# A change to a kernel

A Trainium2 kernel in raw Bass. Each change is traced through the code before it is run; then its result is given, and at the end why.

## The inputs

From the reference program:

~~~python
D_MODEL = 2048
BATCH = 1
SEQ = 256
DEPTH = 2
DEC_BATCH = 8
DEC_SEQ = 1
PAST_LEN = 1024
PAGE_SIZE = 128
CONV_CH = 1024
CONV_WIDTH = 31
CONV_STATE = CONV_WIDTH - 1
MLA_HEADS = 8
QK_NOPE = 128
QK_ROPE = 64
V_DIM = 128
MLA_WIDTH = MLA_HEADS * V_DIM
Q_LORA = 512
KV_LORA = 256
MLA_SCALE = (QK_NOPE + QK_ROPE) ** -0.5
ROPE_BASE = 10000.0
Q_BLOCK = 128
MIX_WIDTH = CONV_CH + MLA_WIDTH
IN_SPLITS = (CONV_CH, CONV_CH, CONV_CH, Q_LORA, KV_LORA, QK_ROPE, MLA_WIDTH)
IN_COLS = 3 * CONV_CH + Q_LORA + KV_LORA + QK_ROPE + MLA_WIDTH
N_MEM = 256
MEM_HEADS = 4
MEM_HEAD_DIM = 128
MEM_WIDTH = MEM_HEADS * MEM_HEAD_DIM
MEM_SCALE = MEM_HEAD_DIM ** -0.5
EPS = 1e-6
kernel_name = "hymba_conformer_mla_memxattn_step"
~~~

The reference program's inputs, by name, type and shape:

~~~text
x_prompt: float32 [1, 256, 2048]
x_sample: float32 [8, 1, 2048]
mem_prompt: float32 [1, 256, 2048]
cache_kv_latent: float32 [80, 2, 128, 256]
cache_k_rope: float32 [80, 2, 128, 64]
state_conv: float32 [8, 2, 30, 1024]
cache_mem_k: float32 [8, 2, 256, 4, 128]
cache_mem_v: float32 [8, 2, 256, 4, 128]
page_table: int32 [8, 8]
norm_mix_pre: float32 [2, 2048]
w_in: float32 [2, 2048, 4928]
conv_w: float32 [2, 31, 1024]
conv_b: float32 [2, 1024]
conv_ln_g: float32 [2, 1024]
conv_ln_b: float32 [2, 1024]
q_norm_g: float32 [2, 512]
w_uq: float32 [2, 512, 8, 192]
kv_norm_g: float32 [2, 256]
w_uk: float32 [2, 256, 8, 128]
w_uv: float32 [2, 256, 8, 128]
w_out: float32 [2, 2048, 2048]
norm_mix_post: float32 [2, 2048]
norm_x_pre: float32 [2, 2048]
norm_mem: float32 [2, 2048]
w_xq: float32 [2, 2048, 4, 128]
w_mk: float32 [2, 2048, 4, 128]
w_mv: float32 [2, 2048, 4, 128]
w_xo: float32 [2, 4, 128, 2048]
norm_x_post: float32 [2, 2048]
~~~

## The kernel

This version passes the check below. Parts that the changes do not touch are left out, as marked.

~~~python
import numpy as np
import concourse.bass as bass
from concourse import mybir
F32 = mybir.dt.float32
F32R = mybir.dt.float32r
I32 = mybir.dt.int32
ALU = mybir.AluOpType
ACT = mybir.ActivationFunctionType
AX = mybir.AxisListType.X
ds = bass.ds
P = 128
D = 2048
KC = D // P
TP = 256
NB = 8
T = TP + NB
# ... lines 17 to 19 left out
CONV_CH, CW = 1024, 31
CS = CW - 1
CC = CONV_CH // P
H, DN, DR, DV = 8, 128, 64, 128
QL, KVL = 512, 256
SCALE = float((DN + DR) ** -0.5)
NM, MH, MD = 256, 4, 128
# ... lines 27 to 34 left out
G_MIX, G_POST, G_XPRE, G_MEM, G_XPOST, C_B, LN_G, LN_B, G_Q, G_KV = 0, 16, 32, 48, 64, 80, 88, 96, 104, 108
NPAR = 110
NU = 72
NG = 84
U_KPE, U_HEAD, U_MK, U_OUT, U_MV, U_XQ, U_XO = 6, 8, 40, 44, 60, 64, 68
NST = 2
# ... lines 41 to 43 left out
        self.sem, self.n, self.first = nc.alloc_semaphore(name), n, first
    def at(self, l, k):
        return l * self.n + (k + self.first)
class Chain:
    def __init__(self, nc, eng, name, n):
        self.eng, self.sem, self.n, self.k, self.l = eng, nc.alloc_semaphore(name), n, 0, 0
# ... lines 50 to 60 left out
def build(nc, A, O):
# ... lines 62 to 64 left out
    whi = sb("whi", [P, 2, D], F32R)
    wlo = sb("wlo", [P, 2, D], F32R)
    stage = sb("stage", [P, NST, D])
# ... lines 68 to 70 left out
    epsv = sb("epsv", [P, 1])
# ... lines 72 to 78 left out
    cwall = sb("cwall", [P, L, CC * CW])
# ... lines 80 to 82 left out
    rowq = sb("rowq", [P, 8])
# ... lines 84 to 96 left out
    ABYTES = KC * T * 4
    BASE = (nc.sbuf_base + 31) // 32 * 32
    def at(name, shape, off, dt=F32):
        n = int(np.prod(shape[1:])) * 4
        assert BASE + off + n <= nc.sbuf_usable_end, (name, BASE + off + n - nc.sbuf_usable_end)
        return nc.alloc_sbuf_tensor_at(name, shape, dt, offset=BASE + off)
    A0, A1, B0, B1, W = 0, ABYTES, 2 * ABYTES, 3 * ABYTES, 4 * ABYTES
    M = W + 42016
    HALF = ABYTES // 2
    Ahi = at("Ahi", [P, KC, T], A0, F32R)
    Alo = at("Alo", [P, KC, T], A1, F32R)
    Bhi = at("Bhi", [P, KC, T], B0, F32R)
    Blo = at("Blo", [P, KC, T], B1, F32R)
    xN = at("xN", [P, 2, D], B0)
    xsN = at("xsN", [NB, D], B1)
# ... lines 112 to 118 stand in the diff
    ysN = at("ysN", [NB, D], A0 + 16384)
    convY = at("convY", [P, CC, T], B0)
    sgc = at("sgc", [P, CC, T], B1)
    sqq = at("sqq", [P, 6, T], B0 + HALF)
    kvO = at("kvO", [P, 2, KVL], B0 + HALF + 6 * T * 4)
    ctxN = at("ctxN", [120, 2, CONV_CH], B1 + HALF)
# ... lines 125 to 142 left out
    wukT = [at(f"wukT{g}", [P, 256], o) for g, o in enumerate((W + 36960, W + 24256, B1 + 15 * T * 4, B0 + 15 * T * 4))]
# ... lines 144 to 160 left out
    mkT = at("mkT", [P, MH, NM], M + 12800)
# ... lines 162 to 164 left out
    HFX = [at(f"HFX{e}", [P, CC, T], (B0, B1)[e]) for e in range(2)]
# ... lines 166 to 168 left out
    mvN = at("mvN", [P, 2, MH, MD], W + 29440)
    mvT = at("mvT", [P, 2, NM], W + 33536)
    mkN = at("mkN", [P, 2, 2, MD], W + 35584)
    qX = at("qX", [P, MH, T], W + 16896)
    R = 96 + NB
    KTO = (W + 21120, W + 25216, M + 4096, M + 8192, A0, A0 + 4096, A0 + 8192, A0 + 12288)
    Kt = [at(f"Kt{b}", [P, 2, MH * MD], KTO[b]) for b in range(NB)]
    KTs = [at(f"KTs{e}", [P, MH, NM], A0 + 16384 + 4096 * e) for e in range(2)]
    sX = [at(f"sX{e}", [P, 2, NM], A0 + 24576 + 2048 * e) for e in range(2)]
    pX = [at(f"pX{e}", [P, 2, TP], A0 + 28672 + 2048 * e) for e in range(2)]
    Vt = [at(f"Vt{b}", [P, 2, MH * MD], (B0, B1)[b // 3] + MH * T * 4 + 4096 * (b % 3)) for b in range(6)]
    Vt += [at("Vt6", [P, 2, MH * MD], M), Kt[4]]
    qm = at("qm", [P, MH, NB, NB], W)
    pm = at("pm", [P, 2, MH, NB, NB], W + 4352)
    dX = at("dX", [R, NM], W + 8192)
    doX = at("doX", [R, MD], W + 9216)
    XOhi = at("XOhi", [P, MH, T], B0, F32R)
    XOlo = at("XOlo", [P, MH, T], B1, F32R)
# ... lines 187 to 194 left out
    def S(name):
        return nc.alloc_semaphore(name)
# ... lines 197 to 202 left out
    stage_full = [S(f"stage_full{s}") for s in range(NST)]
    split_hi = C("split_hi", NU, NST)
    split_lo = C("split_lo", NU, NST)
# ... lines 206 to 212 stand in the diff
    row_sq, row_r, row_diag = S("row_sq"), S("row_r"), S("row_diag")
    mem_sq, mem_scl, taps_mm, taps_ev = S("mem_sq"), S("mem_scl"), S("taps_mm"), S("taps_ev")
    sq_rdy = C("sq_rdy", 8, -4, natural=True)
    stat = C("stat", 8, 0, natural=True)
# ... lines 217 to 226 left out
    ctx_load, wuvD_load, wu_load = S("ctx_load"), S("wuvD_load"), S("wu_load")
# ... lines 228 to 238 left out
    cp_load = [[S(f"cp_load{hf}_{e}") for e in range(3)] for hf in range(2)]
# ... lines 240 to 252 left out
    km_load = [S(f"km_load{e}") for e in range(4)]
    vm_load = S("vm_load")
    m_zero = C("m_zero", 1)
    xs_mm, xm_rdy, xex, xp_rdy, xT_mm, xT_ev, xv_mm, xv_ev = (
        C(n, MH) for n in ("xs_mm", "xm_rdy", "xex", "xp_rdy", "xT_mm", "xT_ev", "xv_mm", "xv_ev"))
# ... lines 258 to 261 left out
    xo_hi, xo_lo = C("xo_hi", MH + 1), C("xo_lo", 1)
    fin_mm, fin_act, fin_dve = S("fin_mm"), S("fin_act"), S("fin_dve")
    st_lat, st_conv, st_y, st_shift = S("st_lat"), S("st_conv"), S("st_y"), S("st_shift")
    st_mk = [S("st_mk0"), S("st_mk1")]
    passed = S("passed")
    def wait_apart(eng, sem, value):
        eng.wait_ge(sem, value)
        eng.sem_inc(passed, 1)
    def bc(ap, shape):
        return ap.to_broadcast(shape)
    w_in = A["w_in"].rearrange("l (k p) n -> p (l k) n", p=P)
    w_out = A["w_out"].rearrange("l (k p) n -> p (l k) n", p=P)
    w_xq = A["w_xq"].rearrange("l (k p) h e -> p (l k) (h e)", p=P)
    w_mk = A["w_mk"].rearrange("l (k p) h e -> p (l k) (h e)", p=P)
    w_mv = A["w_mv"].rearrange("l (k p) h e -> p (l k) (h e)", p=P)
    w_xo = A["w_xo"].rearrange("l h e d -> e (l h) d")
    w_uq = A["w_uq"].rearrange("l (k p) h e -> p (l k) (h e)", p=P)
    w_uk = A["w_uk"].rearrange("l (k p) h e -> p (l k) (h e)", p=P)
    w_uv = A["w_uv"].rearrange("l (k p) h e -> p (l k) (h e)", p=P)
    lat_d = A["cache_kv_latent"].rearrange("g l t r -> t (g l) r")
    kr_d = A["cache_k_rope"].rearrange("g l t r -> t (g l) r")
    mk_d = A["cache_mem_k"].rearrange("b l (t p) h e -> p (b l t) (h e)", p=P)
    mv_d = A["cache_mem_v"].rearrange("b l (t p) h e -> p (b l t) (h e)", p=P)
# ... lines 285 to 292 left out
    state_d = A["state_conv"].rearrange("b l s c -> b (l s) c")
    state_s = A["state_conv"].rearrange("b l s c -> s (b l) c")
    def load_pages(eng, l, n, hf):
# ... lines 296 to 302 left out
        elif n == 1:
            eng.wait_ge(kv_mm.sem, kv_mm.at(l, H))
            wait_apart(eng, conv_done.sem, conv_done.at(l, H))
        elif n == 2:
# ... lines 307 to 328 left out
    head_units += [(COL_G, H - 1), (COL_GM, H - 1)]
    block = nc.Block()
    ctx = block.__enter__()
    @block.sync
# ... lines 333 to 339 stand in the diff
        def load_first(j):
            sp.dma_start(stage[:, j, :].rearrange("p (k n) -> p k n", n=P), w_in[:, 0:KC, COL_KV + P * j:COL_KV + P * (j + 1)]
                         ).then_inc(stage_full[j], 16)
        load_x(0)
        sp.dma_start(xsN[:, :], A["x_sample"].rearrange("b s d -> (b s) d")).then_inc(mem_load, 16)
# ... lines 345 to 349 left out
        for c in credited:
            sp.sem_inc(c.sem, c.first)
        def load(l, u, s, dst, src):
            sp.wait_ge(split_hi.sem, split_hi.at(l, u - NST + 1))
            sp.wait_ge(split_lo.sem, split_lo.at(l, u - NST + 1))
            sp.dma_start(dst, src).then_inc(stage_full[s], 16)
        def block_of(s, n=P):
            return stage[:, s, 0:KC * n].rearrange("p (k n) -> p k n", n=n)
        for l in range(L):
            for j in range(6):
                col = COL_KV + P * j if j < 2 else COL_Q + P * (j - 2)
                if l or j >= NST:
                    load(l, j, j % NST, block_of(j % NST), w_in[:, ds(l * KC, KC), col:col + P])
            for j in range(2):
                dst = stage[:, j, 0:8 * DR].rearrange("p (k n) -> p k n", n=DR)
# ... lines 365 to 381 stand in the diff
            load_pages(sp, l, 2, 0)
            load_pages(sp, l, 3, 0)
            load_mk(3)
            load_pages(sp, l, 4, 0)
            load_pages(sp, l, 5, 0)
            load_out(0)
            load_pages(sp, l, 6, 0)
            load_out(1)
            load_pages(sp, l, 7, 0)
            load_out(2)
            load_out(3)
            sp.dma_start(O["convs"][:, l, 0:CS - 1, :], A["state_conv"][:, l, 1:CS, :]).then_inc(st_shift, 16)
            with sp.Fori(0, 3) as i:
# ... lines 395 to 399 left out
            for j in range(4):
                load(l, U_XQ + j, j % NST, block_of(j % NST), w_xq[:, ds(l * KC, KC), P * j:P * (j + 1)])
            for j in range(4):
                load(l, U_XO + j, j % NST, stage[:, j % NST, :].rearrange("p (k n) -> p k n", n=512),
                     w_xo[:, ds(l * MH, MH), 512 * j:512 * (j + 1)])
        y_d = O["yp"].rearrange("a (t p) d -> p (a t) d", p=P)
        for i in range(8):
            q, t = i // 2, i % 2
            sp.wait_ge(fin_dve, 9 + i + (2 if i >= 2 else 0))
            sp.dma_start(y_d[:, t, 512 * q:512 * q + 512], yR[t][:, 512 * q:512 * q + 512]).then_inc(st_y, 16)
        sp.wait_ge(fin_act, 4)
        sp.dma_start(O["ys"].rearrange("b s d -> (b s) d"), ysN[:, :]).then_inc(st_y, 16)
        sp.wait_ge(st_y, 16 * 9)
        sp.wait_ge(st_shift, 16 * L)
    @block.gpsimd
    def _(pool):
        pool.wait_ge(setup_done, 1)
        for b in range(NB):
            q, j = b // 4, b % 4
            pool.dma_start(dmask[32 * j:32 * j + NB, q * NB:(q + 1) * NB],
                           A["c_dmask"][32 * (j % 2):32 * (j % 2) + NB, (b // 2) * NB:(b // 2 + 1) * NB]
                           ).then_inc(const_load, 16)
        pool.dma_start(ptab[:, :], A["page_table"].rearrange("(a b) g -> a (b g)", a=1)).then_inc(const_load, 16)
        for l in range(L):
            wait_apart(pool, unit_done.sem, unit_done.at(l, 2))
# ... lines 425 to 439 left out
            wait_apart(pool, unit_done.sem, unit_done.at(l, 4 if l else 5))
            if l == 0:
                for e in range(L):
                    pool.dma_start(cwN[e][:, :], A["conv_w"][e]).then_inc(taps_load, 16)
                for t, n in ((cosT, "c_cos"), (sinT, "c_sin"), (cmask, "c_mask")):
                    pool.dma_start(t[:, :], A[n]).then_inc(const_load, 16)
                pool.wait_ge(const_load, 16 * 12)
            load_up(0, 0)
# ... lines 448 to 457 stand in the diff
            wait_apart(pool, ut_ev.sem, ut_ev.at(l, 2))
            pool.dma_start(convp_d[:, ds(l, 1), :].rearrange("s a c -> s (a c)"), uT[0:CS, :]).then_inc(st_conv, 16)
            pool.dma_start(convs_d[:, ds(l * CS + CS - 1, 1), :].rearrange("b a c -> b (a c)"), uT[CS:CS + NB, :]
# ... lines 461 to 471 left out
            def store_rows(s):
                wait_apart(pool, mt_ev.sem, mt_ev.at(l, s + 1))
                if s < MH:
                    pool.dma_start(mkp_d[:, ds(l * 2, 2), s * MD:(s + 1) * MD], mkN[:, s % 2, :, :]).then_inc(st_mk[s % 2], 16)
                else:
                    h = s - MH
                    pool.dma_start(mvp_d[:, ds(l * 2, 2), h * MD:(h + 1) * MD], mvN[:, :, h, :]).then_inc(st_mk[s % 2], 16)
# ... lines 479 to 481 left out
                pool.dma_start(Vt[b][:, :, :], mv_d[:, ds(l * 2 + b * 2 * L, 2), :]).then_inc(vm_load, 16)
            wait_apart(pool, stat.sem, stat.at(l, 6))
            for s in range(2 * MH - 1):
# ... lines 485 to 494 stand in the diff
            nc.gpsimd.memset(pm[:, :, :, :, :], 0.0)
            nc.gpsimd.memset(qm[:, :, :, :], 0.0).then_inc(m_zero.sem, 1)
            wait_apart(pool, kT_mm.sem, kT_mm.at(l, 1))
# ... lines 498 to 506 left out
    def _(pe):
        mm, tr = nc.tensor.matmul, nc.tensor.transpose
        pe.wait_ge(ident_load, 16)
# ... lines 510 to 518 left out
        pe.wait_ge(mem_load, 16)
# ... lines 520 to 541 left out
        def row_factors():
# ... lines 543 to 545 left out
            mm(ST[:, TP:T], ones[0:NB, :], diag[0:NB, TP:T], start=True, stop=True).then_inc(stat.sem, 1)
        def tap_columns():
            pe.wait_ge(taps_load, 16 * L)
            for l in range(L):
                for c in range(CC):
                    o = (l * CC + c) * CW
                    last = tr(U[1][:, o:o + CW], cwN[l][:, c * P:(c + 1) * P], ident[0:CW, 0:CW])
            last.then_inc(taps_mm, 1)
        for l in range(L):
            def unit(u, n, hi, lo, ready=None):
# ... lines 556 to 560 left out
                for k in range(KC):
                    if ready is not None and k % 4 == 0:
                        ready(k // 4)
                    w = slice(k * P, (k + 1) * P)
                    mm(bk[:, 0:cols], whi[:, s, w], hi[:, k, :], start=(k == 0), stop=False)
                    mm(bk[:, 0:cols], whi[:, s, w], lo[:, k, :], start=False, stop=False)
                    last = mm(bk[:, 0:cols], wlo[:, s, w], hi[:, k, :], start=False, stop=(k == KC - 1))
                last.then_inc(unit_done.sem, 1)
            def part(u, n, hi, lo, k0, k1, bk=None, ready=False):
# ... lines 570 to 575 left out
                for k in range(k0, k1):
                    w = slice(k * P, (k + 1) * P)
                    o = bk[:, 0:hi.shape[2]]
                    mm(o, whi[:, s, w], hi[:, k, :], start=(k == 0), stop=False)
                    mm(o, whi[:, s, w], lo[:, k, :], start=False, stop=False)
                    last = mm(o, wlo[:, s, w], hi[:, k, :], start=False, stop=(k == KC - 1))
                if k1 == KC:
                    last.then_inc(unit_done.sem, 1)
            def sums(n, tiles, prev, waits):
# ... lines 585 to 588 left out
                last.then_inc(stat.sem, 1)
# ... lines 590 to 593 left out
            def combine(n, r):
                pe.wait_ge(part_ev.sem, part_ev.at(l, r))
                mm(ST[:, 0:T], ones[:, :], sqs[:, :], start=True, stop=True).then_inc(stat.sem, 1)
# ... lines 597 to 624 left out
            def rope_keys(j):
                pe.wait_ge(split_lo.sem, split_lo.at(l, U_KPE + j + 1))
                for k in range(8):
                    w = slice(k * P, (k + 1) * P)
                    mm(HE[:, 0:T], whi[:, j, w], Ahi[:, 8 * j + k, :], start=(j + k == 0), stop=False)
                    last = mm(HE[:, 0:T], whi[:, j, w], Alo[:, 8 * j + k, :], start=False, stop=(j == 1 and k == 7))
                last.then_inc(unit_done.sem, 1)
# ... lines 632 to 681 left out
            def head_scores(h):
# ... lines 683 to 688 left out
                r = slice(DR * e, DR * e + DR)
# ... lines 690 to 714 left out
            if l == 0:
                pe.wait_ge(taps_ev, 1)
# ... lines 717 to 729 left out
            def keys(n, k):
# ... lines 731 to 736 left out
                elif n:
                    kt_wait(pe, l, n - 1, 3 + k)
                elif k:
# ... lines 740 to 750 left out
            def scores(n):
# ... lines 752 to 757 left out
                for c in range(3):
                    for j in range(4):
                        r = slice(DR * (j % 2), DR * (j % 2) + DR)
# ... lines 761 to 940 left out
            def mem_rows(s):
                src = mkT[:, s, :] if s < MH else mvT[:, s % 2, :]
                pe.wait_ge(u_evac.sem, u_evac.at(l, U_MK + s + 1 if s < MH else U_MV + s - MH + 1))
# ... lines 944 to 971 left out
            def x_scores(h):
                pe.wait_ge(u_evac.sem, u_evac.at(l, U_XQ + h + 1))
# ... lines 974 to 997 left out
            def y_keys(b):
                pe.wait_ge(km_load[b // 2], l * 32 + 32)
                if b == 0:
                    pe.wait_ge(u_evac.sem, u_evac.at(l, U_XO))
                elif b == 4:
                    pe.wait_ge(xex.sem, xex.at(l, MH))
# ... lines 1004 to 1060 left out
            for b in range(NB):
                for t in range(2):
                    for h in range(MH):
# ... lines 1064 to 1076 left out
            for j in range(4):
                pe.wait_ge(split_lo.sem, split_lo.at(l, U_XO + j + 1))
                for q in range(4):
                    bl = 4 * j + q
                    pe.wait_ge(u_evac.sem, u_evac.at(l, U_XO + bl - 1))
                    for k in range(MH):
                        w = slice(k * 512 + q * P, k * 512 + (q + 1) * P)
# ... lines 1084 to 1086 left out
                        last = mm(o, wlo[:, j % 2, w], XOhi[:, k, :], start=False, stop=(k == MH - 1))
                    last.then_inc(unit_done.sem if q == 3 else xo_mm.sem, 1)
# ... lines 1089 to 1092 left out
        def y_turn(i):
            q, t = i // 2, i % 2
            pe.wait_ge(u_evac.sem, u_evac.at(L - 1, U_XO + 4 * q + 4))
            if i < 5:
                pe.wait_ge(fin_dve, (6, 7, 8, 4, 5)[i])
            elif i == 7:
# ... lines 1099 to 1112 left out
        mm(ST[:, 2:2 + NB], ones[:, :], sqt[:, 3, TP:T], start=False, stop=True).then_inc(stat.sem, 1)
# ... lines 1114 to 1124 left out
    def _(act):
        A_ = nc.scalar.activation
        def copy(out, in_, scale=1.0):
            return A_(out, in_, ACT.Copy, scale=scale)
# ... lines 1129 to 1132 left out
        for name, r, n in (("norm_mix_pre", G_MIX, 16), ("norm_mix_post", G_POST, 16), ("norm_x_pre", G_XPRE, 16),
                           ("norm_mem", G_MEM, 16), ("norm_x_post", G_XPOST, 16), ("conv_b", C_B, 8),
                           ("conv_ln_g", LN_G, 8), ("conv_ln_b", LN_B, 8), ("q_norm_g", G_Q, 4), ("kv_norm_g", G_KV, 2)):
            act.dma_start(prow[r:r + n, :, :], A[name].rearrange("l (c p) -> c l p", p=P)
# ... lines 1137 to 1141 left out
        copy(sm[:, 13:14], epsv[:, 0:1])
        def row_squares(t):
# ... lines 1144 to 1146 left out
            else:
                act.wait_ge(mem_load, 16)
            if t:
                act.wait_ge(row_sq, t)
            src, r = (xN[:, t, :], P) if t < 2 else (xsN[:, :], NB)
            A_(junk[0:r, :], src, ACT.Square, accum_out=rowq[0:r, t:t + 1]).then_inc(row_sq, 1)
        def root(stat_k, l, n, scale):
            act.wait_ge(stat.sem, stat_k)
            act.wait_ge(rsq.sem, n)
            A_(stdS[:, :], ST[:, 0:T], ACT.Sqrt, scale=scale, bias=epsv[:, 0:1]).then_inc(std.sem, 1)
        def scaled_root(l, r, scale):
            act.wait_ge(sv_rdy.sem, sv_rdy.at(l, r))
            A_(stdS[:, :], stdS[:, :], ACT.Sqrt, scale=scale, bias=epsv[:, 0:1]).then_inc(std.sem, 1)
        def partial(l, r):
            act.wait_ge(part_mm.sem, part_mm.at(l, r))
            act.wait_ge(stat.sem, stat.at(l, (0, 2, 3, 4, 6)[r - 1]))
            copy(sqs[:, :], ST[:, 0:T]).then_inc(part_ev.sem, 1)
        for l in range(L):
            def hi(u, par2, part=None, half=None, ll=l, first=None):
                s = par2 % 2
                if half != 1:
                    act.wait_ge(stage_full[s], ll * (16 * NU // NST) + (u * (16 // NST) + (16 - s * (16 // NST))))
                    act.wait_ge(unit_done.sem, unit_done.at(ll, u - 1))
                if half is not None:
                    w = slice(half * D // 2, (half + 1) * D // 2)
# ... lines 1172 to 1176 left out
                elif part is None:
# ... lines 1178 to 1181 left out
                ins.then_inc(split_hi.sem, 1)
            def step(u, n):
                act.wait_ge(unit_done.sem, unit_done.at(l, u + 1))
# ... lines 1185 to 1189 left out
            def normed_upper(q):
                act.wait_ge(hf_rdy.sem, hf_rdy.at(l, q + 1))
                act.wait_ge(unit_done.sem, unit_done.at(l, U_KPE + q // 2 + 1))
# ... lines 1193 to 1213 left out
            else:
                for q in range(4):
                    act.wait_ge(x_upd.sem, x_upd.at(l, q - 3))
                    raw_upper(0, q, Ahi, G_MIX, par)
                    A_(yg[:, 4 * q:4 * q + 4, :], xT[:, 4 * q:4 * q + 4, :], ACT.Square).then_inc(sq_rdy.sem, 1)
                    if q == 1:
                        hi(1, 1)
            for j in range(6):
# ... lines 1222 to 1228 left out
                if l == 0 and j == 0:
                    act.wait_ge(row_sq, 2)
                A_(sqq[:, j, :], U[j % 2][:, 0:T], ACT.Square).then_inc(u_evac.sem, 2 if j == 5 else 1)
                if l == 0 and j == 0:
                    row_squares(2)
                    act.wait_ge(row_sq, 3)
                    A_(rowq[:, 4:7], rowq[:, 0:3], ACT.Sqrt, scale=1.0 / D, bias=epsv[:, 0:1]).then_inc(row_sq, 1)
                if l == 0 and j == 1:
                    act.wait_ge(stat.sem, stat.at(0, 1))
                    copy(rsx[:, :], ST[:, 0:T]).then_inc(std.sem, 1)
                if l and j == 0:
                    partial(l, 1)
                    root(stat.at(l, 1), l, rsq.at(l, 0), 1.0 / (32 * D))
# ... lines 1242 to 1261 left out
            def up_copies(h):
# ... lines 1263 to 1265 left out
                elif h == 3:
# ... lines 1267 to 1279 left out
            def glu_halves(u, h, n):
# ... lines 1281 to 1283 left out
                else:
                    A_(tb[:, :], U[1][:, 0:T], ACT.Tanh, scale=0.5).then_inc(u_evac.sem, 1)
            def gate_halves(h, n):
# ... lines 1287 to 1290 left out
                A_(tg[:, :], U[n][:, 0:T], ACT.Tanh, scale=0.5)
                copy(g2[:, :], U[n][:, 0:T], 0.5).then_inc(u_evac.sem, 1)
            def head_exps(h):
                act.wait_ge(m_rdy.sem, m_rdy.at(l, 2 * h + 1))
                A_(sS[:, 0:P], sS[:, 0:P], ACT.Exp, scale=SCALE, bias=sm[:, 2:3], accum_out=sm[:, 4:5])
                A_(sS[:, P:384], sS[:, P:384], ACT.Exp, scale=SCALE, bias=sm[:, 3:4], accum_out=sm[:, 5:6]
# ... lines 1297 to 1309 left out
            hi(U_HEAD + 2, 0)
            glu_halves(U_HEAD, 0, 0)
            scaled_root(l, 2, 1.0 / (32 * QL))
            for q in range(4):
# ... lines 1314 to 1329 stand in the diff
            for h in range(H - 1):
                u = U_HEAD + 2 + 4 * h
                step(u, 0)
# ... lines 1333 to 1338 stand in the diff
                head_exps(h)
                head_norms(h)
                step(u + 2, 2)
                hi(u + 4, 0)
# ... lines 1343 to 1358 left out
            def d_exp(n):
# ... lines 1360 to 1362 left out
                ins = A_(sD[:, 0:KEYS], HC[:, 0:KEYS], ACT.Exp, scale=SCALE, bias=smD[:, e, 2:3], accum_out=smD[:, e, 3:4])
                if g == 0:
                    ins = A_(sD[:, KEYS:KEYS + NB], sD[:, KEYS:KEYS + NB], ACT.Exp, scale=SCALE, bias=smD[:, e, 2:3],
                             accum_out=smD[:, e, 4:5])
                ins.then_inc(dex.sem, 1)
            def d_alpha(n):
                if n % 4:
                    e = n % 2
                    A_(smD[:, e, 5:6], smD[:, 1 - e, 6:7], ACT.Exp, scale=SCALE, bias=smD[:, e, 2:3])
            def mem_upper(r):
                act.wait_ge(mn_mm.sem, mn_mm.at(l, r + 1))
                for c in range(2):
                    k = 2 * r + c
                    A_(Ahi[:, k, 0:NM], U[r % 2][:, c * NM:(c + 1) * NM], ACT.Copy,
                       scale=par[:, G_MEM + k:G_MEM + k + 1]).then_inc(mn_hi.sem, 1)
            def ln_scale(c):
                A_(lnS[c][:, :], convY[:, c, :], ACT.Tanh, scale=lnh[:, c:c + 1], bias=lnh[:, 8 + c:9 + c])
                A_(convY[:, c, :], convY[:, c, :], ACT.Identity, scale=lnh[:, c:c + 1], bias=lnh[:, 8 + c:9 + c]
# ... lines 1381 to 1390 left out
            def squares(half):
# ... lines 1392 to 1395 left out
                A_(lnq[half][:, :, :], convY[:, 4 * half:4 * half + 4, :], ACT.Square).then_inc(ycsq.sem, 1)
# ... lines 1397 to 1444 left out
            root(stat.at(l, 5), l, rsq.at(l, 3), 1.0 / (32 * CONV_CH))
# ... lines 1446 to 1499 left out
            def root_table(n):
                act.wait_ge(std.sem, std.at(l, n))
                A_(sm[:, 12:13], epsv[:, 0:1], ACT.Sqrt)
# ... lines 1503 to 1505 left out
            def block_out(half, m, gain):
# ... lines 1507 to 1509 left out
                if m == 15:
                    A_(sqt[:, 3, :], bk, ACT.Square).then_inc(sq_last.sem, 1)
                    copy(yg[:, m, :], bk, par[:, gain + m:gain + m + 1]).then_inc(u_evac.sem, 1)
                else:
                    copy(yg[:, m, :], bk, par[:, gain + m:gain + m + 1])
                    A_(sqt[:, m % 4, :], bk, ACT.Square).then_inc(u_evac.sem, 1)
            for m in range(16):
# ... lines 1517 to 1520 left out
                elif m < 15:
# ... lines 1522 to 1524 left out
            def mem_out(s):
                act.wait_ge(mt_mm.sem, mt_mm.at(l, s + 1))
                if 2 <= s < MH:
                    act.wait_ge(st_mk[s % 2], l * 64 + 16)
                dst = mkN[:, s % 2, :, :] if s < MH else mvN[:, :, s - MH, :]
                copy(dst, (HC, HE)[s % 2][:, 0:NM].rearrange("p (t n) -> p t n", n=MD)).then_inc(mt_ev.sem, 1)
            root(stat.at(l, 6), l, rsq.at(l, 4), 1.0 / D)
            for s in range(4):
                step(U_MV + s, s)
                if s >= 2:
                    act.wait_ge(mt_mm.sem, mt_mm.at(l, MH + s - 1))
# ... lines 1536 to 1542 left out
                A_(yg[:, 4 * s:4 * s + 4, :], xT[:, 4 * s:4 * s + 4, :], ACT.Square).then_inc(sq_rdy.sem, 1)
# ... lines 1544 to 1547 left out
            def x_probs(h):
# ... lines 1549 to 1551 left out
                for t in range(2):
                    ins = A_(sX[h % 2][:, t, :], (HA, HB)[h % 2][:, t * NM:(t + 1) * NM], ACT.Exp, scale=MSCALE,
                             bias=sm[:, 2 + t:3 + t], accum_out=sm[:, 4 + t:5 + t])
# ... lines 1555 to 1563 left out
            for h in range(MH):
                step(U_XQ + h, h)
                if h == 0:
                    partial(l, 5)
                if h < 3:
                    hi(U_XQ + h + 2, h)
                if h == 0:
                    root(stat.at(l, 7), l, rsq.at(l, 5), 1.0 / (32 * D))
# ... lines 1572 to 1592 left out
            for b in range(3, NB):
                y_keys(b)
                if b == 4:
                    hi(U_XO + 1, 1)
            x_move(3)
            act.wait_ge(ym_rdy.sem, ym_rdy.at(l, 1))
            A_(dX[:, :], ST[0:R, 0:NM], ACT.Exp, scale=MSCALE, bias=sm[0:R, 8:9], accum_out=sm[0:R, 9:10]
# ... lines 1600 to 1607 left out
            for bl in range(16):
                j, q = bl // 4, bl % 4
                if q == 3:
                    step(U_XO + j, j)
# ... lines 1612 to 1614 left out
                if bl in (3, 7):
                    hi(U_XO + j + 2, j, half=0)
                if bl in (4, 8):
                    hi(U_XO + j + 1, j - 1, half=1)
# ... lines 1619 to 1622 left out
            if l < L - 1:
                root(stat.at(l, 8), l, rsq.at(l, 6), 1.0 / D)
        act.wait_ge(stat.sem, stat.at(L - 1, 8))
        act.wait_ge(rsq.sem, rsq.at(L - 1, 6))
        A_(stdS[:, 0:2 + NB], ST[:, 0:2 + NB], ACT.Sqrt, scale=1.0 / D, bias=epsv[:, 0:1]).then_inc(std.sem, 1)
# ... lines 1628 to 1631 left out
    def _(dve):
# ... lines 1633 to 1635 left out
        V.memset(epsv[:, :], EPS)
        V.memset(rowq[:, :], 1.0)
        V.memset(dmask[:, :], 0.0)
        V.memset(uext[:, 0:CS], 0.0).then_inc(setup_done, 1)
        dve.wait_ge(ident_load, 16)
# ... lines 1641 to 1646 left out
        for l in range(L):
            ch.l, ch.k = l, 0
            def lo(u, par2, part=None, ll=l):
                s = par2 % 2
                dve.wait_ge(split_hi.sem, split_hi.at(ll, u + 1))
                if part is None:
                    ins = V.tensor_tensor(wlo[:, s, :], stage[:, s, :], whi[:, s, :].bitcast(F32), ALU.subtract)
                else:
                    d = whi[:, s, 0:8 * P].rearrange("p (k a n) -> p k a n", a=2, n=DR)
                    hh = whi[:, s, 0:8 * P].bitcast(F32).rearrange("p (k a n) -> p k a n", a=2, n=DR)
                    src = stage[:, s, 0:8 * DR].rearrange("p (k n) -> p k n", n=DR)
                    ins = V.tensor_tensor(d[:, :, 1, :], src, hh[:, :, 0, :], ALU.subtract)
                ins.then_inc(split_lo.sem, 1)
# ... lines 1660 to 1680 left out
            def scaled_stat(n):
                dve.wait_ge(stat.sem, stat.at(l, n))
# ... lines 1683 to 1691 left out
            cw = cwall[:, l, :].rearrange("p (c k) -> p c k", k=CW)
            if l == 0:
# ... lines 1694 to 1699 left out
                lo(0, 0)
# ... lines 1701 to 1703 left out
                lo(1, 1)
            else:
                raw_lower(0, 3, Alo, Ahi, G_MIX)
                lo(1, 1)
# ... lines 1708 to 1710 left out
            for j in range(6):
                lo(j + 2, j, part=None if j + 2 < 6 else 1)
                if l and j == 0:
                    recip(1, rsx)
                if l == 0 and j == 0:
                    dve.wait_ge(row_sq, 4)
                    V.reciprocal(rowr[:, 0:3], rowq[:, 4:7]).then_inc(row_r, 1)
# ... lines 1718 to 1740 left out
            lo(8, 0)
            for q in range(1, 4):
                normed_lower(q)
            lo(9, 1)
            if l == 0:
                dve.wait_ge(taps_mm, 1)
                V.tensor_copy(cwall[:, :, :].rearrange("p l n -> p (l n)"), U[1][:, 0:L * CC * CW]).then_inc(taps_ev, 1)
                dve.wait_ge(taps_ev, 1)
            scaled_stat(3)
            dve.wait_ge(kvt_ev.sem, kvt_ev.at(l, 2))
            if l == 0:
                dve.wait_ge(const_load, 16 * 12)
# ... lines 1753 to 1755 left out
            lo(U_HEAD + 2, 0)
# ... lines 1757 to 1762 left out
            ins.then_inc(q_rdy.sem, 1)
            def memory_rows(t):
                if l == 0 and t == 0:
# ... lines 1766 to 1773 stand in the diff
            def query_rope(h):
                i, e = h // 2, h % 2
                if e == 0:
# ... lines 1777 to 1780 left out
            def glu_product(h):
                dve.wait_ge(conv_done.sem, conv_done.at(l, h))
                dve.wait_ge(u_evac.sem, u_evac.at(l, U_HEAD + (4 * h if h else 2)))
                V.scalar_tensor_tensor(uext[:, CS:CS + T], tb[:, :], 1.0, a2[:, :], ALU.add, ALU.mult
                                       ).then_inc(glu.sem, 1)
                dve.wait_ge(glu.sem, glu.at(l, h + 1))
                V.tensor_copy(UT[:, h, :], uext[:, TP:CS + T])
            def taps(h, k0, k1):
                for k in range(k0, k1):
                    a, w = acc[k % 2][:, :], cw[:, h, k:k + 1]
                    if k == 0:
                        ins = V.tensor_scalar(a, uext[:, 0:TP], w, par[:, C_B + h:C_B + h + 1], ALU.mult, ALU.add)
                    elif k == 1:
                        ins = V.tensor_scalar(a, uext[:, 1:1 + TP], w, None, ALU.mult)
                    else:
                        ch.wait(ch.k - 1)
                        ins = V.scalar_tensor_tensor(a, uext[:, k:k + TP], w, a, ALU.mult, ALU.add)
                    ch.step(ins)
            def taps_end(h):
                ch.wait()
                V.tensor_tensor(convY[:, h, 0:TP], acc[0][:, :], acc[1][:, :], ALU.add).then_inc(conv_done.sem, 1)
# ... lines 1802 to 1821 left out
            def conv_gate(h, n):
                dve.wait_ge(u_evac.sem, u_evac.at(l, n))
                V.scalar_tensor_tensor(sgc[:, h, :], tg[:, :], 1.0, g2[:, :], ALU.add, ALU.mult).then_inc(sgc_done.sem, 1)
            def head_gate(h, n):
                dve.wait_ge(u_evac.sem, u_evac.at(l, n))
                V.scalar_tensor_tensor(sg[:, :], tg[:, :], 1.0, g2[:, :], ALU.add, ALU.mult).then_inc(sgm_done.sem, 1)
                dve.wait_ge(sgm_done.sem, sgm_done.at(l, h + 1))
                V.tensor_copy(SGD[:, h, :], sg[:, TP:T])
                dve.wait_ge(att_mm.sem, att_mm.at(l, h + 1))
                V.tensor_tensor(mf[:, :], HC[:, 0:TP], sg[:, 0:TP], ALU.mult).then_inc(mf_rdy.sem, 1)
            def head_lower(h):
                dve.wait_ge(mhi.sem, mhi.at(l, h + 1))
                V.tensor_tensor(Blo[:, h + CC, 0:TP], mf[:, :], Bhi[:, h + CC, 0:TP].bitcast(F32), ALU.subtract
                                ).then_inc(mlo.sem, 1)
            def fresh_conv():
# ... lines 1837 to 1844 left out
                ch.wait()
                ch.step(V.tensor_tensor(dred[:, :, :], dred[:, :, :], convctx[:, :, :, 0], ALU.add))
                ch.wait()
                V.tensor_tensor(convY[:, :, TP:T], dred[:, :, :], bc(par[:, C_B:C_B + CC].unsqueeze(2), [P, CC, NB]), ALU.add
# ... lines 1849 to 1868 stand in the diff
                    taps(h + 1, 8, 15)
                    lo(u + 5, 1)
                    head_gate(h, u + 4)
                    head_lower(h)
                    if h == 3:
                        latent_columns(0)
                    taps(h + 1, 15, 19)
                else:
                    fresh_conv()
                    lo(u + 4, 0)
                    conv_gate(h, u + 3)
                    taps(h + 1, 0, 6)
                    head_gate(h, u + 4)
# ... lines 1882 to 1889 stand in the diff
                dve.wait_ge(kt_mm.sem, kt_mm.at(l, 5 * n + k + 1))
                V.tensor_copy(KT[:, k // 2, :, (k % 2) * P:(k % 2 + 1) * P],
                              kt_bank(n, k)[:, :].rearrange("p (j n) -> p j n", n=P)).then_inc(kt_dve.sem, 1)
            def d_max(n):
# ... lines 1894 to 1958 left out
            def mean_off():
                dve.wait_ge(stat.sem, stat.at(l, 4))
# ... lines 1961 to 1966 left out
            def scale_half(i):
                dve.wait_ge(ycsq.sem, ycsq.at(l, 2))
                c4 = slice(4 * i, 4 * i + 4)
# ... lines 1970 to 1972 left out
            taps(H - 1, 19, CW)
            taps_end(H - 1)
# ... lines 1975 to 1979 left out
            lo(U_MK, 0)
            conv_gate(H - 1, U_MK - 1)
            latent_columns(1)
            head_gate(H - 1, U_MK)
            mem_lower(0)
            head_lower(H - 1)
# ... lines 1986 to 2005 left out
            lo(U_MK + 1, 1)
# ... lines 2007 to 2009 left out
            lo(U_MK + 2, 0)
# ... lines 2011 to 2023 left out
            lo(U_MK + 3, 1)
# ... lines 2025 to 2041 left out
            lo(U_MK + 4, 0)
# ... lines 2043 to 2051 left out
            lo(U_MK + 5, 1)
# ... lines 2053 to 2068 left out
            def add_squares(half, m):
                dve.wait_ge(u_evac.sem, u_evac.at(l, (U_OUT, U_XO)[half] + m + 1))
# ... lines 2071 to 2075 left out
            V.tensor_tensor(wlo[:, 0, 0:D // 2], stage[:, 0, 0:D // 2], whi[:, 0, 0:D // 2].bitcast(F32), ALU.subtract
                            ).then_inc(mfd_lo.sem, 1)
            dve.wait_ge(split_hi.sem, split_hi.at(l, U_OUT + 3))
            V.tensor_tensor(wlo[:, 0, D // 2:D], stage[:, 0, D // 2:D], whi[:, 0, D // 2:D].bitcast(F32), ALU.subtract
                            ).then_inc(split_lo.sem, 1)
            for m in range(15):
                if m:
                    lo(U_OUT + m + 2, m)
                    add_squares(0, m)
            def residual(n, q):
                c4 = slice(4 * q, 4 * q + 4)
# ... lines 2087 to 2091 left out
            lo(U_MV + 1, 1)
            residual(0, 0)
            lo(U_MV + 2, 0)
            residual(0, 1)
            raw_lower(8, 0, Blo, Bhi, G_XPRE)
            lo(U_MV + 3, 1)
            residual(0, 2)
            raw_lower(8, 1, Blo, Bhi, G_XPRE)
            lo(U_MV + 4, 0)
# ... lines 2101 to 2103 left out
            lo(U_MV + 5, 1)
            def x_query(h):
                dve.wait_ge(unit_done.sem, unit_done.at(l, U_XQ + h + 1))
# ... lines 2107 to 2132 left out
            lo(U_XQ + 2, 0)
# ... lines 2134 to 2136 left out
            lo(U_XQ + 3, 1)
# ... lines 2138 to 2141 left out
            lo(U_XQ + 4, 0)
# ... lines 2143 to 2151 left out
            dve.wait_ge(u_evac.sem, u_evac.at(l, U_XO))
# ... lines 2153 to 2158 left out
            x_max(3)
            y_keys(1)
            x_norm(3)
            y_keys(2)
# ... lines 2163 to 2170 stand in the diff
            V.tensor_scalar(sm[0:R, 8:9], sm[0:R, 10:11], -MSCALE, None, ALU.mult).then_inc(ym_rdy.sem, 1)
            dve.wait_ge(ypT_mm.sem, ypT_mm.at(l, 1))
            for t in range(2):
                ins = V.tensor_copy(pm[:, t, :, :, :].rearrange("p h b c -> p h (b c)")[:, :, 0:NB * NB:NB + 1],
                                    HC[:, t * P:(t + 1) * P].rearrange("p (h x) -> p h x", x=32)[:, :, 0:NB])
            ins.then_inc(ypT_ev.sem, 1)
# ... lines 2177 to 2182 stand in the diff
            for bl in range(1, 15):
                add_squares(1, bl)
                if l == L - 1 and bl <= 8:
                    i = bl - 1
# ... lines 2187 to 2189 left out
                if bl in (4, 8):
                    lo(U_XO + bl // 4 + 1, bl // 4 - 1)
                if l + 1 < L and bl == 14:
                    lo(0, 0, ll=l + 1)
# ... lines 2194 to 2221 left out
_OUTS = [("yp", (1, TP, D)), ("ys", (NB, 1, D)), ("latp", (1, L, TP, KVL)), ("kpep", (1, L, TP, DR)),
         ("convp", (1, L, CS, CONV_CH)), ("mkp", (1, L, NM, MH, MD)), ("mvp", (1, L, NM, MH, MD)),
# ... lines 2224 to 2255 left out
~~~

## The check

Each version is built for the chip and then run in the instruction-level simulator with its race detector on. The run must end, and the outputs must be finite and agree with the reference within bounds. A version can fail by a data race, a semaphore race, a deadlock, NaN or inf, wrong values, a read of memory that it has not written, or a refusal by the build. The simulator fills memory that was never written with NaN and refuses most reads of bytes that still belong to an earlier tile.

## Change 1, to the kernel above

~~~diff
--- before.py
+++ after.py
@@ -112,7 +112,7 @@
     memN = [at(f"memN{t}", [P, D], M + 4 * D * t) for t in range(2)]
     diag = at("diag", [P, T], W + 40960)
     junk = nc.alloc_sbuf_tensor_at("junk", [P, D], mybir.dt.bfloat16, offset=BASE + W)
-    junkM = nc.alloc_sbuf_tensor_at("junkM", [P, D], mybir.dt.bfloat16, offset=BASE + W + 33888)
+    junkM = nc.alloc_sbuf_tensor_at("junkM", [P, D], mybir.dt.bfloat16, offset=BASE + B0 + HALF + 2 * T * 4)
     prow = at("prow", [NPAR, L, P], B1 + 8192)
     cwN = [at(f"cwN{e}", [CW, CONV_CH], W + (20096, 33888)[e]) for e in range(L)]
     yR = [at(f"yR{t}", [P, D], (M, A0 + 4096)[t]) for t in range(2)]
@@ -206,7 +206,7 @@
     unit_done = C("unit_done", NU, 2)
     u_evac = C("u_evac", NG, 2)
     xo_mm = C("xo_mm", 12)
-    ident_load, const_load, mem_load, mem_again = S("ident_load"), S("const_load"), S("mem_load"), S("mem_again")
+    ident_load, const_load, mem_load, mem_row = S("ident_load"), S("const_load"), S("mem_load"), S("mem_row")
     x_load = [S(f"x_load{q}") for q in range(4)]
     mix_load, row_load, taps_load = S("mix_load"), S("row_load"), S("taps_load")
     pro_mm, pro_act, pro_dve, setup_done = S("pro_mm"), S("pro_act"), S("pro_dve"), S("setup_done")
@@ -333,7 +333,6 @@
     def _(sp):
         sp.dma_start(ident[:, :], A["c_ident"]).then_inc(ident_load, 16)
         x_d = A["x_prompt"].rearrange("a (t p) d -> p (a t) d", p=P)
-        mem_d = A["mem_prompt"].rearrange("a (t p) d -> p (a t) d", p=P)
         def load_x(q):
             w = slice(512 * q, 512 * q + 512)
             sp.dma_start(xN[:, :, w], x_d[:, :, w]).then_inc(x_load[q], 16)
@@ -365,17 +364,14 @@
                 load(l, U_KPE + j, j, dst, w_in[:, ds(l * KC + 8 * j, 8), COL_KPE:COL_KPE + DR])
             for j, (col, h) in enumerate(head_units):
                 load(l, U_HEAD + j, j % NST, block_of(j % NST), w_in[:, ds(l * KC, KC), col + h * P:col + (h + 1) * P])
-                if l == 0 and j == 1:
-                    for t in range(2):
-                        for w in (slice(0, D // 2), slice(D // 2, D)):
-                            sp.dma_start(memN[t][:, w], mem_d[:, t, w]).then_inc(mem_load, 16)
-                    sp.wait_ge(const_load, 16 * 12)
             def load_mk(j):
                 load(l, U_MK + j, j % NST, block_of(j % NST), w_mk[:, ds(l * KC, KC), P * j:P * (j + 1)])
             def load_out(j):
                 load(l, U_OUT + j, j % NST, block_of(j % NST), w_out[:, ds(l * KC, KC), j * P:(j + 1) * P])
             load_mk(0)
             load_mk(1)
+            if l == 0:
+                sp.wait_ge(const_load, 16 * 12)
             load_pages(sp, l, 0, 0)
             load_pages(sp, l, 1, 0)
             load_mk(2)
@@ -448,10 +444,10 @@
             wait_apart(pool, kvt_ev.sem, kvt_ev.at(l, 1))
             pool.dma_start(latp_d[:, ds(l * 2, 2), :], kvO[:, :, :]).then_inc(st_lat, 16)
             for i in range(3):
-                if l and i < 2:
+                if i < 2:
                     wait_apart(pool, unit_done.sem, unit_done.at(l, U_HEAD + 2 + 2 * i))
                     pool.dma_start(memN[i][:, :], A["mem_prompt"].rearrange("a (t p) d -> p (a t) d", p=P)[:, i, :]
-                                   ).then_inc(mem_again, 16)
+                                   ).then_inc(mem_row, 16)
                 load_up(i + 1, i * 2 + 2)
             load_pages(pool, l, 0, 1)
             load_pages(pool, l, 1, 1)
@@ -485,10 +481,10 @@
                 store_rows(s)
                 if s in (0, 2, 4, 5):
                     load_keys((0, 2, 4, 5).index(s))
-            wait_apart(pool, unit_done.sem, unit_done.at(l, U_XQ))
+            store_rows(2 * MH - 1)
+            wait_apart(pool, split_hi.sem, split_hi.at(l, U_XQ + 4))
             for b in range(4, NB):
                 load_keys(b)
-            store_rows(2 * MH - 1)
             load_values(6)
             pool.wait_ge(x_upd.sem, x_upd.at(l, 4))
             wait_apart(pool, stat.sem, stat.at(l, 7))
@@ -1314,16 +1310,18 @@
                 act.wait_ge(ctx_mm.sem, ctx_mm.at(l, q + 1))
                 copy(convctx[:, 2 * q:2 * q + 2, :, :].rearrange("p c b s -> p (c b s)"),
                      (HA, HB, HC, HD)[q][:, 0:480]).then_inc(ctx_ev.sem, 1)
-            if l == 0:
-                act.wait_ge(mem_load, 16 * 5)
-                act.wait_ge(row_sq, 4)
-                act.wait_ge(taps_ev, 1)
-                for t in range(2):
-                    if t:
-                        act.wait_ge(mem_sq, 1)
-                    A_(junkM[:, :], memN[t][:, :], ACT.Square, accum_out=rowq[:, t:t + 1]).then_inc(mem_sq, 1)
-                act.wait_ge(mem_sq, 2)
-                A_(rowq[:, 4:6], rowq[:, 0:2], ACT.Sqrt, scale=1.0 / D, bias=epsv[:, 0:1]).then_inc(mem_sq, 1)
+            def memory_squares(h):
+                if h == 1:
+                    act.wait_ge(row_sq, 4)
+                    act.wait_ge(stat.sem, stat.at(0, 4))
+                    act.wait_ge(mem_row, 32)
+                if h == 2:
+                    act.wait_ge(mem_sq, 1)
+                if h in (1, 2):
+                    A_(junkM[:, :], memN[h - 1][:, :], ACT.Square, accum_out=rowq[:, h - 1:h]).then_inc(mem_sq, 1)
+                if h == 3:
+                    act.wait_ge(mem_sq, 2)
+                    A_(rowq[:, 4:6], rowq[:, 0:2], ACT.Sqrt, scale=1.0 / D, bias=epsv[:, 0:1]).then_inc(mem_sq, 1)
             step(U_HEAD + 1, 1)
             hi(U_HEAD + 3, 1)
             glu_halves(U_HEAD + 1, 0, 1)
@@ -1333,6 +1331,8 @@
                 hi(u + 2, 0)
                 glu_halves(u, h + 1, 0)
                 up_copies(h)
+                if l == 0:
+                    memory_squares(h)
                 step(u + 1, 1)
                 hi(u + 3, 1)
                 glu_halves(u + 1, h + 1, 1)
@@ -1766,8 +1766,7 @@
                     dve.wait_ge(mem_sq, 3)
                     V.reciprocal(rowr[:, 0:2], rowq[:, 4:6]).then_inc(row_r, 1)
                     dve.wait_ge(row_r, 2)
-                if l:
-                    dve.wait_ge(mem_again, 32 * l)
+                dve.wait_ge(mem_row, 32 * l + 32)
                 ins = V.tensor_scalar(memN[t][:, :], memN[t][:, :], rowr[:, t:t + 1], None, ALU.mult)
                 if t:
                     ins.then_inc(mem_scl, 1)
@@ -1849,20 +1848,35 @@
                                 ).then_inc(dconv.sem, 1)
             lo(U_HEAD + 3, 1)
             glu_product(0)
-            taps(0, 0, 19)
+            taps(0, 0, 10)
             for h in range(H - 1):
                 u = U_HEAD + 2 + 4 * h
                 lo(u + 2, 0)
                 query_rope(h)
-                taps(h, 19, CW)
-                taps_end(h)
+                if h == 0:
+                    taps(0, 10, 20)
+                else:
+                    taps(h, 19, CW)
+                    taps_end(h)
                 head_max(h)
                 lo(u + 3, 1)
                 if h == 3:
                     head_latent(0)
-                glu_product(h + 1)
+                if h:
+                    glu_product(h + 1)
                 head_recip(h)
-                if h < H - 2:
+                if h == 0:
+                    taps(0, 20, CW)
+                    taps_end(0)
+                    glu_product(1)
+                    lo(u + 4, 0)
+                    conv_gate(0, u + 3)
+                    taps(1, 0, 8)
+                    lo(u + 5, 1)
+                    head_gate(0, u + 4)
+                    head_lower(0)
+                    taps(1, 8, 19)
+                elif h < H - 2:
                     taps(h + 1, 0, 8)
                     lo(u + 4, 0)
                     conv_gate(h, u + 3)
@@ -1882,8 +1896,8 @@
                     lo(u + 5, 1)
                     head_lower(h)
                     taps(h + 1, 6, 19)
-                if h in (2, 3):
-                    memory_rows(h - 2)
+                if h in (4, 5):
+                    memory_rows(h - 4)
             def kt_evac(n, k):
                 if k == 1:
                     dve.wait_ge(ds_mm.sem, ds_mm.at(l, n))
@@ -2163,8 +2177,6 @@
             x_out(2)
             for b in range(3, NB):
                 y_keys(b)
-                if b == 5:
-                    lo(U_XO + 1, 1)
             dve.wait_ge(ys_mm.sem, ys_mm.at(l, NB))
             ch.step(V.tensor_reduce(sm[0:R, 10:11], ST[0:R, 0:NM], AX, ALU.max))
             ch.wait()
@@ -2177,6 +2189,7 @@
             x_out(3)
             dve.wait_ge(yex.sem, yex.at(l, 1))
             V.reciprocal(sm[0:R, 11:12], sm[0:R, 9:10]).then_inc(yr_rdy.sem, 1)
+            lo(U_XO + 1, 1)
             dve.wait_ge(xo_hi.sem, xo_hi.at(l, MH + 1))
             V.tensor_tensor(XOlo[:, :, TP:T], HC[:, 256:384].rearrange("p (h x) -> p h x", x=32)[:, :, 0:NB],
                             XOhi[:, :, TP:T].bitcast(F32), ALU.subtract).then_inc(xo_lo.sem, 1)
~~~

### Trace

1. Hunks in order:
- `junkM` (bf16 [P, 2048], 4096 bytes) moves from W+33888 to B0+HALF+2*T*4.
- Semaphore `mem_again` becomes `mem_row`.
- SP loses `mem_d`, the four `memN` loads and their `mem_load` increments. Its `const_load` wait moves behind `load_mk(1)`.
- Pool loads `memN[0]` and `memN[1]` in every layer, incrementing `mem_row`.
- Pool does `store_rows(7)` earlier, and the key loads for b=4..7 wait on `split_hi`.
- ACT's memory squares leave the pre-head block and become `memory_squares(h)`, called in the head loop at layer 0, with waits on `row_sq`, `stat` and `mem_row`.
- DVE waits `mem_row` at 32*l+32, head 0's taps are reordered, and `memory_rows` moves to h=4 and 5.
- DVE's `lo(U_XO + 1, 1)` moves from b==5 to after `yr_rdy`.

2. `junkM` bytes. T=264, so a slot of T floats is 1056 bytes, ABYTES=16896 and HALF=8448. `sqq` covers B0+HALF+0..6336. `junkM` covers +2112..6208, which is `sqq` slots 2 to 5. `kvO` starts at +6336 and is clear. `convY` ends at 8*1056=8448, the start of `sqq`, so it is clear too. What does `sqq` hold? ACT writes `sqq[:, j, :]` for j in 0..5. j<2 are the KV columns and j=2..5 the Q columns (`COL_KV + P * j if j < 2 else COL_Q`). So `junkM` may be written only after PE has summed the four Q squares.

3. The chosen wait is `act.wait_ge(stat.sem, stat.at(0, 4))`. `stat = C("stat", 8, 0, natural=True)`, with at(l,k)=l*n+k+first, gives the value 4. What are the eight counts? Count 1 is the input norm (`stat.at(0, 1)` then `copy(rsx...)`; in layer 1, `root(stat.at(l, 1), ..., 1.0 / (32 * D))`). Count 3 is the Q norm: DVE's `scaled_stat(3)` is the last one before the heads, and ACT's `scaled_root(l, 2, 1.0 / (32 * QL))` stands just before them. Count 2 falls between and is left for the KV norm. Count 5 is the conv variance (`root(stat.at(l, 5), ..., 1.0 / (32 * CONV_CH))`). Count 4 is what `mean_off` waits for (`dve.wait_ge(stat.sem, stat.at(l, 4))`), the mean of the convolution's LayerNorm. Counts 6, 7 and 8 are the post-mix, pre-x and post-x norms. That makes eight norms for n=8.

4. Could another increment make 4 arrive early? `partial` waits `stat.at(l, (0, 2, 3, 4, 6)[r - 1])` before copying ST into `sqs`, and `combine(n, r)` then adds one. So r=2 follows count 2 and gives 3 (Q), r=3 follows 3 and gives 4 (mean), and r=4 follows 4 and gives 5 (variance). `row_factors` adds one, which is layer 0's count 1. A spare layer-0 increment would also make `mean_off` and `root(stat.at(l, 5)...)` read too early in the passing kernel. The bodies of `sums` and the PE call sites are left out, but the printed consumers fix this numbering.

5. When can the mean exist? It sums `convY` over all eight channel chunks. `convY[:, 7, 0:TP]` is written by `taps_end(H - 1)`, printed after DVE's head loop (`taps(H - 1, 19, CW)`, `taps_end(H - 1)`). `taps(7)` needs `glu_product(7)`, which waits `u_evac.at(l, U_HEAD + 4 * 7)`, count 36. ACT makes those evacuations in its own head loop through `glu_halves`.

6. Run ACT in layer 0.
- h=0: u=10. `step(10, 0)`, `hi(12, 0)`, `glu_halves`, `up_copies(0)`. `memory_squares(0)` matches no branch. Then the rest of head 0, with `head_exps(0)`, `head_norms(0)` and `hi(14, 0)`.
- h=1: u=14. `step(14, 0)`, `hi(16, 0)`, `glu_halves(14, 2, 0)`, `up_copies(1)`, then `memory_squares(1)`. `row_sq` is 4 already. Then ACT waits for stat >= 4.

At this point stat is 3. ACT has not reached `step(15, 1)`, `hi(17, 1)`, `glu_halves(15, 2, 1)` or `head_exps(1)`. The ScalarE queue is strict FIFO and this wait stands in its stream, so nothing later on ACT can overtake it.

7. Does anyone else get to count 4? DVE's `glu_product(2)` waits for u_evac count U_HEAD+8=16, reached only by ACT's second half for chunk 2, which is behind the wait. Hence `conv_done` never reaches 3. PE cannot run unit 17, whose `split_hi` comes from ACT's `hi(17, 1)`. The copy for the mean, `partial(l, 3)`, is also an ACT instruction, and it must increment `part_ev` before `combine` can make 4. So even the last step to 4 sits behind the wait for 4. The cycle is ACT wait, then `part_ev`, then PE combine, then `stat`, then ACT, and no schedule breaks it.

8. Is the `mem_row` 32 wait sound on its own? Pool issues `memN[0]` after unit_done at U_HEAD+2=10 and `memN[1]` after 12. ACT at h=1 has passed `step(14, 0)`, so those counts hold, apart from `load_up` waits, whose bodies are left out. DVE's 32*l+32 gives 32 and 64, matching two DMAs of 16 per layer. Both DMAs must be complete at 32, so sharing the semaphore is harmless.

9. `mem_load` now gets 16 from `xsN` only. The printed waits are ACT's 16 and PE's 16; the removed wait for 16*5 has gone with its loads. `const_load` stays in front of `load_pages`, which uses the page table.

10. DVE head 0: taps 0..10, 10..20 and 20..31 cover all 31. `glu_product(1)` follows `taps_end(0)` and meets `conv_done`. `head_recip(0)` now precedes `glu_product(1)`. ACT's h=0 `head_exps` follows the chunk-1 halves, which need only `glu_product(0)` as far as printed. No second cycle shows.

11. Pool's keys: `split_hi.at(l, U_XQ + 4)` covers unit 67. Its `hi` waits `unit_done.at(l, 66)`, beyond the old count U_XQ=64, so the guard is stronger. `lo(U_XO + 1, 1)` comes after `yex`, still ahead of PE's j=1 wait. ACT split that unit at b==4, before its `dX` exp, so DVE's wait is met.

12. Weighing: the scratch over `sqq[2:6]` needs nothing later than the Q statistic, count 3, but the code waits for the conv mean, count 4, halfway through the loop that feeds that mean. The stop is certain on every schedule and comes before any `junkM` write. The other moved parts show no earlier fault. The forecast is a deadlock in layer 0, with ACT held at h=1.

Verdict before the run: it deadlocks (chance of passing: 5 in 100).

### Result

The version deadlocked.

~~~text
DeadlockException: Deadlock detected!
simulate(): machine quiescent with 12 timeline(s) still parked — deadlock:
  Core 0: PE waits for ACT, ACT waits for PE.
  The program has branches, so an instruction said to be still to come may never run.
  Core 0: PE is stuck at I-4874 (Matmult, kernel.py:704): p_rdy (Sem161) is 2 and must be >= 3. ACT I-13231 (Activation, kernel.py:1124) would add 1, but comes 8 instructions after I-13219, where ACT is stuck; 14 more instructions would add to it.
  Core 0: ACT is stuck at I-13219 (EventSemaphore, just before kernel.py:1321): stat (Sem130) is 3 and must be >= 4. PE I-6363 (Matmult, kernel.py:592) would add 1, but comes 1395 instructions after I-4874, where PE is stuck; 12 more instructions would add to it.
  Core 0: SP is stuck at I-327 (EventSemaphore, just before kernel.py:354): split_hi (Sem102) is 19 and must be >= 20. ACT I-13224 (Activation, kernel.py:1124) would add 1, but comes 3 instructions after I-13219, where ACT is stuck; 126 more instructions would add to it.
  Core 0: PL is stuck at I-2246 (EventSemaphore, just before kernel.py:429): kv_mm (Sem157) is 3 and must be >= 5. PE I-5000 (Matmult, kernel.py:675) would add 1, but comes 119 instructions after
~~~

## Trying a fix

Step 7 found this cycle: the message has ACT before line 1321 with `stat` at 3 of 4, and PE short of `p_rdy` 3, which ACT I-13231 would raise. `junkM` covers `sqq[2:6]`, so the repair can name the Q statistic, count 3; no other printed wait repeats the slip.

~~~diff
--- before.py
+++ after.py
@@ -1314,5 +1314,5 @@
                 if h == 1:
                     act.wait_ge(row_sq, 4)
-                    act.wait_ge(stat.sem, stat.at(0, 4))
+                    act.wait_ge(stat.sem, stat.at(0, 3))
                     act.wait_ge(mem_row, 32)
                 if h == 2:
~~~

Count 3 follows PE's sum over the Q squares and is already present where ACT stopped, so the wait still guards `sqq[2:6]` and closes no cycle. Next comes `mem_row` 32: Pool's shortfall of `kv_mm`, 3 of 5, likely belongs to `load_up(2, 4)`, behind both `memN` loads. `Bhi[:, 10:14]` shares `junkM`'s bytes, but head 2's write likely comes after the second square. The left-out lines and the later moved parts remain the risk. Chance of passing: 86 in 100.

The patched version passed the check.

The pass confirms that the wait for count 3 ends the stall and that the race detector accepts `junkM` over `sqq[2:6]`; the patched version was not run on a chip. The patch cures the fault and gives up no part of the change. The forecast guessed at left-out lines for `load_up(2, 4)` and for head 2's write to `Bhi`. The pass agrees with both, but no run tested either alone, nor any other hunk.

## Why change 1 failed

The rule is that a wait may not need an increment that depends on a later instruction of its own queue. It follows from the code and the message. Before the change the squares stood ahead of the head loop, with `junkM` off `sqq`, so they needed no wait on `stat`; their `taps_ev` wait covered `cwN[1]`, which began at the same address. A chip would hang too, since the Trainium skill's hang page names unsatisfiable semaphore waits as a cause; not run.

The trace in hindsight. The forecast was right, and by the real cause. Steps 3 to 7 decided it: the numbering of `stat`, ACT's position at h=1, and the mean lying behind ACT's own later work. The trace closed the cycle through `part_ev`; PE in fact stopped earlier, at `p_rdy`, which is a nearer link of the same dependence.

Step 12 is false in "halfway through the loop": h=1 is the second of seven trips. Step 3 is false in "eight norms": counts 4 and 5 are the mean and the variance of one LayerNorm, so the eight counts are eight statistics; its numbering of them holds.

Steps 3, 4 and 7 rested partly on the left-out PE call sites, and step 8 on the left-out `load_up` body. The pass of the patched version supports steps 8 to 11 in the simulator.

To carry over. When scratch moves onto a live buffer behind a wait on a shared counter, number that counter's increments, pick the one of the last reader of those bytes or a later one, and check that none needed for it depends on work later in the waiting engine's own queue.
